# Modulated hybrid attention layer followed by a product-key expert layer

A Trainium2 kernel in Tile, and a series of changes to it. Each change is traced through the code, then its result is given.

The kernel builds the modulation vector `mod` from streamed `w_ada` parts, normalizes and shifts `x`, and projects it with three-product split-precision matmuls. A step loop over `items` issues the input and output projection matmuls on TensorE, while generators add rotary attention, gated linear attention and the residual. The second half ranks keys per head, writes expert gates densely for the first `DENSE` column blocks and by accumulating scatter into the DRAM tiles `spread` for the rest, and sums over `u` and `v` blocks in a loop over `j`. Pools with a few slots per tag rotate the weights, splits and PSUM banks. Dependencies tracked per tile order the engines, and `manual_schedule` holds the engines it names to the order of the code.

## The inputs

The reference program's inputs, by name, type and shape:

~~~text
x: float32 [1, 256, 2048]
c: float32 [1, 2048]
positions: int32 [1, 256]
w_ada: float32 [2048, 12288]
b_ada: float32 [12288]
norm1_g: float32 [2048]
w_in: float32 [2048, 6160]
gla_w_a2: float32 [16, 512]
gla_b_a: float32 [512]
gla_norm_g: float32 [128]
moba_q_norm_g: float32 [128]
moba_k_norm_g: float32 [128]
w_out: float32 [2048, 2048]
norm2_g: float32 [2048]
peer_w_q: float32 [2048, 2048]
peer_sub_keys: float32 [8, 2, 128, 128]
peer_u: float32 [16384, 2048]
peer_v: float32 [16384, 2048]
~~~

## The kernel

This version passes the check below. Parts that the changes do not touch are left out, as marked.

~~~python
import math
from contextlib import ExitStack
import numpy as np
import concourse.bass as bass
import concourse.tile as tile
from concourse import mybir
from concourse._compat import with_exitstack
F32 = mybir.dt.float32
F32R = mybir.dt.float32r
F16 = mybir.dt.float16
I32 = mybir.dt.int32
U32 = mybir.dt.uint32
AF = mybir.ActivationFunctionType
OP = mybir.AluOpType
AX = mybir.AxisListType
PSUM = bass.MemoryType.PSUM
D = 2048
T = 256
KB = D // 128
EPS = 1e-6
NJ = 128
GROUPS = ((0, 16), (16, 24), (40, 24))
DENSE = 64
HEAD = 4
AHEAD = 16
EARLY = 4
ATLAST = 1
ROOM = 8
IDLE = 1
START = 2
SPLITS = 3
LOADS = 7
EARLYX = 4
WFIRST = 5
WMORE = 2
ON_V = (121,)
ANGLES = 12
SMALL = 2
FIRST_COLS = ((0, 2), (16, 2), (2, 2), (18, 2))
FIRSTS = (7, 20, 41, 54)
ROPES = (65, 66, 69, 73)
ATTENDS = (76, 79, 79, 83, 85, 86)
GLA = 90
SILU = 98
GATE = 104
RESID = 111
LEAD = -30
SLOPE = 20
MORE = 42
GATE_SCALE = 4096.0
NEG = -3.0e38
MASKED = -1.0e30
# ... lines 53 to 63 left out
def hybrid_layer(ctx, tc, x, c, pos, w_ada0, w_ada, w_gate, b_cols, n1g, w_in, w_ga, wa2, ba, gla_g, q_g, k_g,
                 w_out, n2g, w_q, keys, u, v, out, dbg=None):
    nc = tc.nc
    V, S, G, P = nc.vector, nc.scalar, nc.gpsimd, nc.tensor
    consts = ctx.enter_context(tc.tile_pool(name="consts", bufs=1))
    hTp = ctx.enter_context(tc.tile_pool(name="hTp", bufs=4))
    dram = ctx.enter_context(tc.tile_pool(name="dram", bufs=1, space=bass.MemoryType.DRAM))
    ctx.enter_context(tc.manual_schedule(engines={mybir.EngineType.SP}))
    def dump(name, ap):
        if dbg and name in dbg:
            nc.sync.dma_start(out=dbg[name], in_=ap)
    def const(shape, dtype, name):
        return consts.tile(shape, dtype, name=name)
# ... lines 77 to 96 left out
    spread = [dram.tile([NJ - DENSE + 1, 128, 128], F32, name=f"spread{tt}") for tt in range(2)]
    def load(src, pool, width=2048):
        raw = pool.tile([128, width], F32, name="raw")
        if len(src.shape) == 3:
            nc.sync.dma_start(out=raw.rearrange("p (b n) -> p b n", b=src.shape[1]), in_=src)
        else:
            nc.sync.dma_start(out=raw, in_=src)
        return raw
    def rstd_of(pool, ss, n, width, tag):
        r = pool.tile([128, n], F32, name=tag, tag=tag)
        G.tensor_scalar(r, ss, 1.0 / width, EPS, op0=OP.mult, op1=OP.add)
        G.tensor_tensor(r, r, nhalf[:, :n], op=OP.pow)
        return r
    clock = {"PE": 0.0}
    def pe(out, lhs, rhs, **kw):
        clock["PE"] += rhs.free_size() / 1000 * (0.422 if rhs.dtype == F32R else 0.836)
        P.matmul(out, lhs, rhs, **kw)
    def mm3(ps, lh, ll, rh, rl, start, stop):
        pe(ps, lh, rh, start=start, stop=False)
        pe(ps, lh, rl, start=False, stop=False)
        pe(ps, ll, rh, start=False, stop=stop)
    sc = const([128, KB], F32, "sc")
    def ada_step(ch, b, acc, raw):
        for k in range(2):
            kb = 2 * b + k
            w = raw[:, 512 * k:512 * (k + 1)]
            if kb == 0:
                V.tensor_scalar(acc, w, sc[:, 0:1], None, op0=OP.mult)
            else:
                V.scalar_tensor_tensor(acc, w, sc[:, kb:kb + 1], acc, op0=OP.mult, op1=OP.add)
    def ada_end(ch, acc, ps):
        with tc.high_priority():
            mod_of(4 * ch, 4, acc, ps)
    def mod_of(m, n, acc, ps):
        for k in range(n):
            pe(ps[:, k:k + 1], acc[:, 128 * k:128 * (k + 1)], ones[:, 0:1], start=True, stop=True)
        V.tensor_tensor(mod[:, m:m + n], ps[:, 0:n], bcol[:, m:m + n], op=OP.add)
    def split_hi(r, pool=None, tag="hl"):
        t = (pool or hlp).tile([128, 2, 1024], F32R, name="hl", tag=tag)
        S.activation(t[:, 0], r, AF.Copy)
        return t
    def split_lo(r, t, eng):
        eng.tensor_tensor(t[:, 1], r, t[:, 0].bitcast(F32), op=OP.subtract)
        return t
    def split(r, eng):
        return split_lo(r, split_hi(r), eng)
    def shifted(k0, n, zT, which):
        full = w4([128, n, T], "full")
        for k in range(n):
            V.tensor_scalar(full[:, k], zT[:, k], acol[:, which, k0 + k:k0 + k + 1],
                            mod[:, 48 * which + k0 + k:48 * which + k0 + k + 1], op0=OP.mult, op1=OP.add)
        return full
    def hi_of(full, t=None, k0=0, n=4):
        if t is None:
            t = hTp.tile([128, 2, 4, T], F32R, name="hT")
        S.activation(t[:, 0, k0:k0 + n], full, AF.Copy)
        return t
    def lo_of(full, t, k0=0, n=4):
        V.tensor_tensor(t[:, 1, k0:k0 + n], full, t[:, 0, k0:k0 + n].bitcast(F32), op=OP.subtract)
        return t
    def a_cols(which, k0, n=4):
        V.scalar_tensor_tensor(acol[:, which, k0:k0 + n], mod[:, 48 * which + 16 + k0:48 * which + 16 + k0 + n],
                               1.0, ncol[:, which, k0:k0 + n], op0=OP.add, op1=OP.mult)
    front = ExitStack()
    pj = ctx.enter_context(tc.tile_pool(name="pj", bufs=1))
    rawp = ctx.enter_context(tc.tile_pool(name="rawp", bufs=6))
    hlp = ctx.enter_context(tc.tile_pool(name="hl1", bufs=4))
    adap = front.enter_context(tc.tile_pool(name="adap", bufs=3))
    c1 = front.enter_context(tc.tile_pool(name="c1", bufs=1))
    wk = front.enter_context(tc.tile_pool(name="wk", bufs=2))
    psA = front.enter_context(tc.tile_pool(name="psA", bufs=2, space=PSUM))
    def w4(shape, name, dtype=F32):
        return wk.tile(shape, dtype, name=name, tag="w4", bufs=3)
    def w2(shape, name, dtype=F32):
        return wk.tile(shape, dtype, name=name, tag="w2", bufs=3)
    def mm_ps(name="mm"):
        return psA.tile([128, 512], F32, name=name, tag="mm", bufs=3)
    def tp_ps(name="tp"):
        return psA.tile([128, 512], F32, name=name, tag="tp", bufs=2)
    def at_ps(name="at"):
        return psA.tile([128, 512], F32, name=name, tag="at", bufs=2)
    def big(name, slot):
        return pj.tile([128, 2048], F32, name=name, tag=f"pj{slot}")
    EN = mybir.EngineType
    ordered = ExitStack()
    ordered.enter_context(tc.manual_schedule(engines={EN.PE, EN.DVE, EN.Activation, EN.Pool}))
    def pair_of(name):
        t = hTp.tile([128, 2, 2048], F32, name=name, tag="x2", bufs=1)
        return [t[:, 0], t[:, 1]]
# ... lines 186 to 190 left out
    def ada_load():
        if ada["loaded"] < len(columns):
            g, b = columns[ada["loaded"]]
            m, n = groups[g]
            coming.append((load((w_ada0[g, b] if n == 2 else w_ada[m // 4, b]), adap, 1024), m, n, b))
            ada["loaded"] += 1
    def ada_op():
        if not coming:
            return
        raw, m, n, b = coming.pop(0)
        w, nk = 128 * n, 8 // n
        if b == 0:
            ada["acc"] = psA.tile([128, 512], F32, name="acc", tag="acc", bufs=1)
        acc = ada["acc"][:, 0:w]
        for k in range(nk):
            kb = nk * b + k
            part = raw[:, w * k:w * (k + 1)]
            if kb == 0:
                V.tensor_scalar(acc, part, sc[:, 0:1], None, op0=OP.mult)
            elif kb < KB - 1:
                V.scalar_tensor_tensor(acc, part, sc[:, kb:kb + 1], acc, op0=OP.mult, op1=OP.add)
            else:
                total = adap.tile([128, 512], F32, name="total", bufs=2)
                V.scalar_tensor_tensor(total[:, 0:w], part, sc[:, kb:kb + 1], acc, op0=OP.mult, op1=OP.add)
                due.append((m, n, total))
        ada["done"] += 1
        ada_load()
    def ada_ends():
        while due:
            m, n, total = due.pop(0)
            mod_of(m, n, total, tp_ps("ada_ps"))
    def ada_until(n):
        while ada["done"] < n:
            ada_op()
            if len(due) == 2:
                ada_ends()
        ada_ends()
# ... lines 228 to 235 left out
    def w_load():
        if len(raws) < len(weights_in):
            kind, q, n, i = weights_in[len(raws)][:4]
            raws.append(load(w_in[n, q, i] if kind == "in" else w_out[q, n, i // 2, i % 2], rawp, 1024))
    def w_split(eng=G):
        if len(parts) < len(weights_in):
            parts.append(split(raws[len(parts)], eng))
# ... lines 243 to 251 left out
    cmask = c1.tile([128, 128], F32, name="cmask")
    V.tensor_scalar(cmask, jp, 0.0, MASKED, op0=OP.is_gt, op1=OP.mult)
    low = c1.tile([128, 128], F32, name="low")
    V.tensor_scalar(low, jp, 0.0, 0.0625, op0=OP.is_ge, op1=OP.mult)
    V.memset(low[0:64, 64:128], 0.0)
    upp = c1.tile([128, 128], F32, name="upp")
    V.tensor_scalar(upp, jp, 0.0, 0.0625, op0=OP.is_lt, op1=OP.mult)
    V.memset(upp[64:128, 0:64], 0.0)
    allow = c1.tile([128, 128], U32, name="allow")
    V.tensor_scalar(allow, low, 0.0, None, op0=OP.is_gt)
    chunk_of = c1.tile([128, 2], F32, name="chunk_of")
# ... lines 263 to 265 left out
    ss = [wk.tile([128, 2], F32, name="ssh") for _ in range(2)]
# ... lines 267 to 272 left out
    for tt in range(2):
        V.tensor_tensor(ss[tt][:, 0:1], ss[tt][:, 0:1], ss[tt][:, 1:2], op=OP.add)
        for _ in range(2 - 2 * tt):
            ada_op()
        rs.append(rstd_of(wk, ss[tt][:, 0:1], 1, D, "rs"))
    for tt in range(2):
        S.activation(xs[tt], xs[tt], AF.Copy, scale=rs[tt])
    zTt = [hTp.tile([128, 2048], F32, name=name, tag="hT") for name in ("zTa", "zTb")]
    def turn_x(p2s):
        for p2 in p2s:
            ps = tp_ps()
            for k in range(2):
                for tt in range(2):
                    kb = 2 * p2 + k
                    P.transpose(ps[:, 256 * k + 128 * tt:256 * k + 128 * (tt + 1)], xs[tt][:, 128 * kb:128 * (kb + 1)], ident)
            S.activation(zTt[p2 // 4][:, 512 * (p2 % 4):512 * (p2 % 4 + 1)], ps, AF.Copy)
            yield
# ... lines 290 to 292 left out
        ada_op()
        if ada["done"] in (WFIRST, WFIRST + 1):
            w_load()
    h1 = [None] * 4
    def first_h(q, k0=0, n=4):
        ada_until(16 * q + 4 * (k0 + n))
        yield
        a_cols(0, 4 * q + k0, n)
        zT4 = zTt[q // 2][:, 1024 * (q % 2):1024 * (q % 2 + 1)].rearrange("p (k t) -> p k t", k=4)
        full = shifted(4 * q + k0, n, zT4[:, k0:k0 + n], 0)
        yield
        h1[q] = hi_of(full, h1[q], k0, n)
        yield
        lo_of(full, h1[q], k0, n)
    def run(gen):
        for _ in gen:
            pass
    for _ in range(WMORE):
        w_load()
    run(first_h(0, 0, 2))
    parts.append(split(raws[0], V))
    w_split()
    wa2t = c1.tile([32, 512], F32, name="wa2t")
    glag = c1.tile([128, 128], F32, name="glag")
    qkg = c1.tile([128, 2, 32], F32, name="qkg")
    qkcol = c1.tile([128, 2], F32, name="qkcol")
    wga = w2([128, KB * 16], "wga")
    while ada["done"] < 10:
        ada_op()
        w_load()
    nc.sync.dma_start(out=wga, in_=w_ga)
    gahl = c1.tile([128, 2, KB * 16], F32R, name="gahl")
    ga = c1.tile([128, 2, 16], F32, name="ga")
    def small_loads():
        D_ = nc.sync
        D_.dma_start(out=posi, in_=pos)
        S.activation(gahl[:, 0], wga, AF.Copy)
        yield
        V.tensor_copy(posf, posi)
        V.tensor_tensor(gahl[:, 1], wga, gahl[:, 0].bitcast(F32), op=OP.subtract)
        D_.dma_start(out=wa2t[0:16], in_=wa2)
        D_.dma_start(out=wa2t[16:17], in_=ba)
        for tt in range(2):
            G.tensor_scalar(ang[:, tt, 1], freq, posf[:, tt:tt + 1], None, op0=OP.mult)
        yield
        D_.dma_start(out=glag, in_=bass.AP(tensor=gla_g.tensor, offset=gla_g.offset, ap=[[0, 128], [1, 128]]))
        for i, g in enumerate((q_g, k_g)):
            D_.dma_start(out=qkg[:, i], in_=bass.AP(tensor=g.tensor, offset=g.offset, ap=[[0, 128], [1, 32]]))
            D_.dma_start(out=qkcol[:, i:i + 1], in_=bass.AP(tensor=g.tensor, offset=g.offset, ap=[[1, 128], [1, 1]]))
        yield
        D_.dma_start(out=ncol[:, 1], in_=n2g)
    cs = c1.tile([128, 2, 2, 16], F32, name="cs")
    tabs = c1.tile([128, 2, 2, 4, 16], F32, name="tabs")
    freq = c1.tile([128, 16], F32, name="freq")
    fr = np.power(np.float32(500000.0), -np.arange(16, dtype=np.float32) * np.float32(2.0 / 32))
    for i in range(16):
        G.memset(freq[:, i:i + 1], float(fr[i]))
    posf = c1.tile([128, 2], F32, name="posf")
    ang = c1.tile([128, 2, 2, 16], F32, name="ang")
    kk = c1.tile([128, 2, 2, 16], F32, name="kk")
    magic = 1.5 * 2.0 ** 23
    def reduce_by(a, k, period, bits, n):
        V.tensor_scalar(k, a, 1.0 / period, magic, op0=OP.mult, op1=OP.add)
        V.tensor_scalar(k, k, magic, None, op0=OP.subtract)
        for p in _pieces(period, bits, n):
            V.scalar_tensor_tensor(a, k, -p, a, op0=OP.mult, op1=OP.add)
    def angle_steps():
# ... lines 360 to 372 left out
        for i in range(2):
            for j, (c_, g_) in enumerate(((0, 0), (1, 1), (0, 1), (1, 0))):
                V.tensor_tensor(tabs[:, i, :, j], cs[:, :, c_], qkg[:, i:i + 1, 16 * g_:16 * (g_ + 1)].to_broadcast([128, 2, 16]), op=OP.mult)
            yield
        yield
    mq, mk, mv, gqk, gv, gg = [big(n, i) for i, n in enumerate(("mq", "mk", "mv", "gqk", "gv", "gg"))]
    held = {}
    def project(q, n, hf, group, part):
        first, last = (q, hf) == group[0], (q, hf) == group[-1]
        if first:
            held["ps"] = [mm_ps(), mm_ps()]
        pss = held["ps"]
        ks = range(2 * hf, 2 * hf + 2)
        for tt in range(2):
            for k in ks:
                ts, cs_ = slice(128 * tt, 128 * (tt + 1)), slice(512 * (k % 2), 512 * (k % 2 + 1))
                mm3(pss[tt], h1[q][:, 0, k, ts], h1[q][:, 1, k, ts], part[:, 0, cs_], part[:, 1, cs_],
                    first and k == ks[0], last and k == ks[1])
        if not last:
            return None
        pga = None
        if n == 7:
            pga = mm_ps("pga")
            rows = [(q_, k) for q_, hf_ in group for k in range(2 * hf_, 2 * hf_ + 2)]
            for tt in range(2):
                for q_, k in rows:
                    ts, cs_ = slice(128 * tt, 128 * (tt + 1)), slice(16 * (4 * q_ + k), 16 * (4 * q_ + k + 1))
                    mm3(pga[:, 16 * tt:16 * (tt + 1)], h1[q_][:, 0, k, ts], h1[q_][:, 1, k, ts], gahl[:, 0, cs_], gahl[:, 1, cs_],
                        (q_, k) == rows[0], (q_, k) == rows[-1])
        def after():
            for tt in range(2):
                o = (mq, mk, mv, gqk, gv, gg)[n // 2][:, 1024 * tt + 512 * (n % 2):1024 * tt + 512 * (n % 2 + 1)]
                if q == 0 and hf == 0:
                    S.activation(o, pss[tt], AF.Copy)
                else:
                    V.tensor_tensor(o, o, pss[tt], op=OP.add)
            if pga is not None:
                p3 = pga[:, 0:32].rearrange("p (t r) -> p t r", t=2)
                if q == 0 and hf == 0:
# ... lines 412 to 416 left out
    mixm = [hTp.tile([128, 2, 4, T], F32R, name="mixm", tag="hT") for _ in range(2)]
    scale = 128.0 ** -0.5
    def rope(tt, i):
# ... lines 420 to 424 left out
        ss8 = wk.tile([128, 8], F32, name="ss8")
# ... lines 426 to 448 left out
    def attend(tt, h0):
# ... lines 450 to 461 left out
        mx = wk.tile([128, nh], F32, name="mx")
        V.tensor_reduce(mx, sm, AX.X, OP.max, negate=True)
        yield
        den = wk.tile([128, nh], F32, name="den")
# ... lines 466 to 489 left out
    gaT = c1.tile([32, T], F32, name="gaT")
    V.memset(gaT, 1.0)
    mixg = []
    def gate_silu():
        for tt in range(2):
            g2 = gg[:, 1024 * tt:1024 * (tt + 1)]
            S.activation(g2, g2, AF.Silu)
        yield
        for tt in range(2):
            g3 = gg[:, 1024 * tt:1024 * (tt + 1)].rearrange("p (h d) -> p h d", h=8)
            V.tensor_tensor(g3, g3, glag[:, None, :].to_broadcast([128, 8, 128]), op=OP.mult)
            yield
    def gla():
# ... lines 503 to 558 left out
        decs = wk.tile([128, 2, 8], F32, name="dec")
# ... lines 560 to 569 left out
        def scores(tt, par):
            pa = at_ps("pa")
            qdT, kdT = gTT[:, 1024 * tt:1024 * tt + 512], gTT[:, 1024 * tt + 512:1024 * (tt + 1)]
            rows = slice(64 * par, 64 * par + 64)
            for h in range(4):
                cols = slice(128 * h, 128 * (h + 1))
                pe(pa[:, cols], kdT[rows, cols], qdT[rows, cols], start=True, stop=True)
            return pa
        def masked(tt, par, pa):
            am = quarter(tt, par)
            V.memset(am, 0.0)
            V.copy_predicated(am.rearrange("p (h l) -> p h l", h=4), allow[:, None, :].to_broadcast([128, 4, 128]),
                              pa.rearrange("p (h l) -> p h l", h=4))
        def update(cc):
            tt, trow = cc // 2, slice(64 * (cc % 2), 64 * (cc % 2 + 1))
            pup = tp_ps("pup")
            for hh in range(8):
                rows = slice(64 * (hh % 2), 64 * (hh % 2) + 64)
                pe(pup[rows, 128 * (hh // 2):128 * (hh // 2 + 1)], quarter(tt, 3)[trow, 64 * hh:64 * (hh + 1)],
                         gv[trow, 1024 * tt + 128 * hh:1024 * tt + 128 * (hh + 1)], start=True, stop=True)
            return pup
        def updated(cc, pup):
            for hp in range(4):
                hs, dc = slice(128 * hp, 128 * (hp + 1)), 2 * hp + cc % 2
                V.scalar_tensor_tensor(before[cc + 1][:, hs], before[cc][:, hs], decs[:, cc // 2, dc:dc + 1], pup[:, hs],
                                       op0=OP.mult, op1=OP.add)
# ... lines 596 to 607 left out
        def taken(tt, po_):
            oo = w4([128, 8, 128], "oo")
            sq = ges[tt][:, 0:1024].rearrange("p (h d) -> p h d", h=8)
            for par in range(2):
                o3 = po_[par].rearrange("p (h d) -> p h d", h=4)
                S.activation(oo.rearrange("p (h b) d -> p b h d", b=2)[:, par], o3, AF.Copy)
                S.activation(sq.rearrange("p (h b) d -> p b h d", b=2)[:, par], o3, AF.Square)
            return oo, sq
        def normed(tt, oo, sq):
            ss8 = wk.tile([128, 8], F32, name="ss8")
# ... lines 618 to 647 left out
        mixg.extend(hTp.tile([128, 2, 4, T], F32R, name="mixg", tag="hT") for _ in range(2))
# ... lines 649 to 671 left out
    ssx = c1.tile([128, 2, 4], F32, name="ssx")
    x2 = pair_of("x2")
    gate1 = []
    def gate_one():
        ada_until(96)
        gate1.append(big("gate1", 3))
        for q in range(4):
            dg = w2([128, 512], "dg")
# ... lines 680 to 682 left out
            ps = tp_ps("g1")
            pe(ps, ones, dg, start=True, stop=True)
            S.activation(gate1[0][:, 512 * q:512 * (q + 1)], ps, AF.Copy)
    def out_project(half, n, i, part):
        mix = (mixm, mixg)[half]
        ns = slice(512 * n, 512 * (n + 1))
        if i == 0:
            held["ps"] = [mm_ps(), mm_ps()]
        pss = held["ps"]
        for tt in range(2):
            for k in range(2):
                kb = 2 * i + k
                ts, cs_ = slice(128 * tt, 128 * (tt + 1)), slice(512 * k, 512 * (k + 1))
                mm3(pss[tt], mix[kb // 4][:, 0, kb % 4, ts], mix[kb // 4][:, 1, kb % 4, ts],
                    part[:, 0, cs_], part[:, 1, cs_], kb == 0, kb == 7)
        if i < 3:
            return None
        def after():
            for tt in range(2):
                t = x2[tt][:, ns]
                if half == 0:
                    S.activation(t, pss[tt], AF.Copy)
# ... lines 705 to 709 left out
            if half == 1:
                active.append(turned(n))
        return after
    def residual():
        for n in range(4):
            ns = slice(512 * n, 512 * (n + 1))
            xr = [w2([128, 512], "xr") for _ in range(2)]
            for tt in range(2):
# ... lines 718 to 724 left out
    def turned(n):
        if n % 2 == 0:
            z2.append(big("z2", n).rearrange("p (k t) -> p k t", k=8))
        yield
        yield
        for k2 in range(2):
            ps = tp_ps()
            for k in range(2):
                for tt in range(2):
                    kb = 4 * n + 2 * k2 + k
                    P.transpose(ps[:, 256 * k + 128 * tt:256 * k + 128 * (tt + 1)], x2[tt][:, 128 * kb:128 * (kb + 1)], ident)
            k0 = 4 * (n % 2) + 2 * k2
            S.activation(z2[n // 2][:, k0:k0 + 2], ps.rearrange("p (k t) -> p k t", k=2), AF.Copy)
# ... lines 738 to 740 left out
    begins += zip(ROPES, [rope(i % 2, i // 2) for i in range(4)])
    begins += zip(ATTENDS, [attend(*a) for a in ((0, 0), (0, 4), (1, 0), (1, 2), (1, 4), (1, 6))])
    active, after, at = [], None, 0
    while len(parts) < SPLITS:
        w_split()
    for step, it in enumerate(items):
        ada_ends()
        if it:
            while len(raws) < min(len(weights_in), at + LOADS):
                w_load()
            w_split(V if step in ON_V else G)
            nxt = (project if it[0] == "in" else out_project)(*it[1:], parts[at])
            at += 1
        else:
            nxt = None
        while coming and 1.456 * (len(raws) + ada["loaded"]) + LEAD < clock["PE"] + (SLOPE * step + MORE * max(0, step - 58)) / 100:
            ada_op()
        if after:
            after()
        after = nxt
        active += [g for at_, g in begins if at_ == step]
        active = [g for g in active if next(g, g) is not g]
    if after:
        after()
# ... lines 765 to 772 left out
    rs = []
    for tt in range(2):
        ss1 = wk.tile([128, 1], F32, name="ss")
        V.tensor_reduce(ss1, ssx[:, tt], AX.X, OP.add)
        rs.append(rstd_of(wk, ss1, 1, D, "rs"))
    ada_op()
    ada_ends()
    dg = w2([128, T], "dg")
    for tt in range(2):
        V.tensor_scalar(dg[:, 128 * tt:128 * (tt + 1)], ident, rs[tt], None, op0=OP.mult)
    rows = at_ps("rows")
    pe(rows[:, 0:T], ones, dg, start=True, stop=True)
    h2 = []
    for q in range(4):
        ada_until(112 + 16 * q)
        a_cols(1, 4 * q)
        full = w4([128, 4, T], "full")
        t = hTp.tile([128, 2, 4, T], F32R, name="hT")
        for k in range(4):
# ... lines 792 to 795 left out
        for k in range(4):
            kb = 4 * q + k
            V.scalar_tensor_tensor(t[:, 1, k], full[:, k], mod[:, 48 + kb:49 + kb], t[:, 0, k].bitcast(F32),
                                   op0=OP.add, op1=OP.subtract)
        h2.append(t)
    ordered.close()
    dump("mod", mod[:, 0:80])
    if dbg:
        for tt in range(2):
            dump(f"x2_{tt}", x2[tt])
        for q in range(4):
            dump(f"h2_{q}", h2[q].bitcast(F32))
    zeros = w4([128, 1024], "zeros")
    G.memset(zeros, 0.0)
    blank = []
    for tt in range(2):
        flat = spread[tt].rearrange("j i t -> (j i t)").rearrange("(p r n) -> p r n", p=128, n=832)
        blank += [(flat[:, r], zeros[:, 0:832]) for r in range(10)]
    def blank_out():
        if blank:
            o, i = blank.pop(0)
            nc.sync.dma_start(out=o, in_=i)
    idx = const([128, 2, T], F16, "idx")
    ghl = const([128, T, 2], F16, "ghl")
    sel = selt[:, 0:768].rearrange("p (a b c) -> p a b c", a=2, b=3)
    tv = [selt[:, 1024 + 128 * tt:1152 + 128 * tt].rearrange("p (h k) -> p h k", h=8) for tt in range(2)]
    def q_head(h, mid=None):
        qt = adap.tile([128, 2, T], F32, name="qt", tag="raw")
        order = [(cc, hf) for hf in range(2) for cc in range(2)] if h == 0 else [(cc, hf) for cc in range(2) for hf in range(2)]
        parts, pq = {}, {}
        for cc, hf in order:
            if h == 0 or hf == 0:
                for f in ((hf,) if h == 0 else range(2)):
                    if h > 0:
                        blank_out()
                    parts[cc, f] = split(load(w_q[2 * h + cc, f], rawp, 1024), (G, V)[cc * f])
            if hf == 0:
                pq[cc] = mm_ps("pq")
        runs = [(cc, 4 * i) for i in range(4) for cc in range(2)] if h == 0 else [(cc, 4 * i) for cc in range(2) for i in range(4)]
        for cc, k0 in runs:
            for kb in range(k0, k0 + 4):
                pt_ = parts[cc, kb // 8]
                cs_ = slice(128 * (kb % 8), 128 * (kb % 8 + 1))
                hq = h2[kb // 4]
                mm3(pq[cc][:, 0:T], pt_[:, 0, cs_], pt_[:, 1, cs_], hq[:, 0, kb % 4], hq[:, 1, kb % 4], kb == 0, kb == KB - 1)
            if mid and (cc, k0) == (0, 4):
                mid()
            if k0 == 12:
                S.activation(qt[:, cc], pq[cc][:, 0:T], AF.Copy)
        return qt
    def top_k(h, qt, pair):
        ipos, indf = pair
        for tt in range(2):
            ps = at_ps("sps")
            for cc in range(2):
                P.matmul(ps[:, 128 * cc:128 * (cc + 1)], qt[:, cc, 128 * tt:128 * (tt + 1)],
                         ktile[:, 128 * (2 * h + cc):128 * (2 * h + cc + 1)], start=True, stop=True)
            tk = w4([128, 3, 256], "tk")
            sv = tk[:, 0].rearrange("p (c k) -> p c k", c=2)
            sr = tk[:, 1].rearrange("p (c k) -> p c k", c=2)
# ... lines 856 to 859 left out
            val = wk.tile([128, 2, 16], F32, name="val")
            ind = wk.tile([128, 2, 16], U32, name="ind")
# ... lines 862 to 878 left out
    def pick(h, pair):
        ipos, indf = pair
        rc = selt[:, 1664:1792].bitcast(U32).rearrange("p (a k) -> p a k", a=2)
        flat = ipos.rearrange("p t h k -> p (t h k)")
        V.tensor_scalar(rc[:, 0], flat, 3, None, op0=OP.logical_shift_right)
        V.tensor_scalar(rc[:, 1], flat, 7, None, op0=OP.bitwise_and)
        ab = selt[:, 1792:2048].rearrange("p (a k) -> p a k", a=4)
        V.tensor_copy(ab[:, 0:2], rc)
        row, col, t0, t1 = (ab[:, i] for i in range(4))
        V.scalar_tensor_tensor(t0, row, 9.0, col, op0=OP.is_ge, op1=OP.mult)
        V.tensor_scalar(t1, row, 1.0, 8.0, op0=OP.is_equal, op1=OP.mult)
        V.tensor_tensor(row, row, t0, op=OP.add)
        V.tensor_tensor(col, col, t0, op=OP.subtract)
        V.tensor_scalar(row, row, 1.0, 0.0, op0=OP.subtract, op1=OP.max)
        V.tensor_tensor(col, col, t1, op=OP.add)
        eqs = []
        for tt in range(2):
            for cc in range(2):
                eq = w2([128, 2, 16, 16], "eq")
                V.tensor_tensor(eq, ab[:, cc, 32 * tt:32 * (tt + 1)].rearrange("p (h k) -> p h k", h=2)[:, :, :, None].to_broadcast([128, 2, 16, 16]),
                                io16[:, None, None, :].to_broadcast([128, 2, 16, 16]), op=OP.is_equal)
                G.tensor_tensor(eq, eq, indf[:, tt, cc, :, None, :].to_broadcast([128, 2, 16, 16]), op=OP.mult)
                eqs.append((eq, sel[:, tt, cc, 16 * h:16 * (h + 2)].rearrange("p (h k) -> p h k", h=2)))
        return eqs
    def picked(eqs):
        for eq, o in eqs:
            V.tensor_reduce(o, eq, AX.X, OP.add)
    gels = [big(f"gel{i}", i).rearrange("p (j t) -> p j t", j=8) for i in range(2)]
    def gel_of(j):
        return gels[j % AHEAD // 8][:, j % 8]
    def u_half(j, hf):
        return split(load(u[j, :, 1024 * hf:1024 * (hf + 1)], rawp, 1024), G if j < EARLY else V)
    def u_steps(j, place, parts=None):
        pa = place("pa")
        for kb in range(KB):
            if kb % 8 == 0:
                part = parts[kb // 8] if parts else u_half(j, kb // 8)
            cs_ = slice(128 * (kb % 8), 128 * (kb % 8 + 1))
            hq = h2[kb // 4]
            mm3(pa[:, 0:T], part[:, 0, cs_], part[:, 1, cs_], hq[:, 0, kb % 4], hq[:, 1, kb % 4], kb == 0, kb == KB - 1)
            if kb == KB - 1:
                S.activation(gel_of(j), pa[:, 0:T], AF.Gelu)
            if kb % 2:
                yield
    def u_block(j, place, parts=None):
        for _ in u_steps(j, place, parts):
            pass
    def u_wide(j, pa, parts):
        for kb in range(KB):
            part, cs_ = parts[kb // 8], slice(128 * (kb % 8), 128 * (kb % 8 + 1))
            hq = h2[kb // 4]
            if kb == KB - 1:
                pe(pa[:, 0:T], part[:, 1, cs_], hq[:, 0, kb % 4], start=False, stop=False)
            pe(pa.rearrange("p (s t) -> p s t", s=2), part[:, 0, cs_], hq[:, :, kb % 4], start=kb == 0, stop=kb == KB - 1)
            if kb < KB - 1:
                pe(pa[:, 0:T], part[:, 1, cs_], hq[:, 0, kb % 4], start=False, stop=False)
        def add():
            both = dk.tile([128, T], F32, name="both", bufs=1)
            V.tensor_copy(both, pa[:, 0:T])
            V.tensor_tensor(both, both, pa[:, T:2 * T], op=OP.add)
            S.activation(gel_of(j), both, AF.Gelu)
        return add
    kept = dram.tile([2, 128, 2048], F32, name="kept")
    ctx.enter_context(tc.manual_schedule(engines={mybir.EngineType.PE}))
    qts, pair, eqs = {0: q_head(0)}, None, []
    def rank(h):
        nonlocal pair, eqs
        if h % 2 == 0:
            b0 = 1280 + 192 * (h // 2 % 2)
            pair = (selt[:, b0:b0 + 64].bitcast(U32).rearrange("p (t h k) -> p t h k", t=2, h=2),
                    selt[:, b0 + 64:b0 + 192].rearrange("p (t c h k) -> p t c h k", t=2, c=2, h=2))
        top_k(h, qts.pop(h), pair)
        picked(eqs)
        eqs = pick(h - 1, pair) if h % 2 else []
    for h in range(8):
        early = h < min(ROOM, 7)
        if h < 7:
            qts[h + 1] = q_head(h + 1, (lambda: rank(h)) if early else None)
        else:
            for j in range(ATLAST):
                u_block(j, mm_ps)
        if h == 1:
            for tt in range(2):
                nc.sync.dma_start(out=kept[tt], in_=x2[tt])
        if not early:
            rank(h)
    picked(eqs)
    for j in range(ATLAST, EARLY):
        u_block(j, mm_ps)
    for tt in range(2):
        ex = wk.tile([128, 8, 16], F32, name="ex")
        V.tensor_tensor(ex, tv[tt], tv[tt][:, :, 0:1].to_broadcast([128, 8, 16]), op=OP.subtract)
        S.activation(ex, ex, AF.Exp)
        den = wk.tile([128, 8], F32, name="ss8")
        V.tensor_reduce(den, ex, AX.X, OP.add)
        V.reciprocal(den, den)
        V.tensor_tensor(sel[:, tt, 2].rearrange("p (h k) -> p h k", h=8), ex,
                        den[:, :, None].to_broadcast([128, 8, 16]), op=OP.mult)
        jm = wk.tile([128, 128], F32, name="jm")
        G.tensor_scalar(jm, sel[:, tt, 1], float(DENSE - 1), 0.0, op0=OP.subtract, op1=OP.max)
        ip = wk.tile([128, 128], F32, name="ip")
# ... lines 980 to 992 left out
    gp = ctx.enter_context(tc.tile_pool(name="gp", bufs=1, reuse_waits="tile"))
    dk = ctx.enter_context(tc.tile_pool(name="dk", bufs=2, reuse_waits="tile"))
    psU = ctx.enter_context(tc.tile_pool(name="psU", bufs=1, space=PSUM, reuse_waits="tile"))
    own = [(0, 0), (1, 0), (1, 1), (2, 0), (3, 0), (3, 1)]
    banks = ["out%d%d" % o for o in own[:2]] + ["A", "rot"] + ["out%d%d" % o for o in own[2:]]
    def bank(tag, name=None, shape=(128, 512)):
        return psU.tile(list(shape), F32, name=name or tag, tag=tag)
    group_of = [n for n, (_, nj) in enumerate(GROUPS) for _ in range(nj)]
    gates = {}
    def gates_of(n):
        if n not in gates:
            if n % 2:
                gates[n] = [(0, 16, hTp.tile([128, 16, T], F32, name="G", tag="x2", bufs=1)),
                            (16, 8, pj.tile([128, 8, T], F32, name="G", tag="pj5"))]
            else:
                gates[n] = [(0, 24, gp.tile([128, 24, T], F32, name="G", tag="G"))]
        return gates[n]
    def gate_of(j):
        n = group_of[j]
        k = j - GROUPS[n][0]
        return next(t[:, k - k0] for k0, nk, t in gates_of(n) if k0 <= k < k0 + nk)
    def g_hot(n, t0, nt):
        j0, nj = GROUPS[n]
        eqj = dk.tile([128, nt, nj], F16, name="eqj")
        V.tensor_tensor(eqj, io128[:, None, j0:j0 + nj].to_broadcast([128, nt, nj]),
                        idx[:, 1, t0:t0 + nt, None].to_broadcast([128, nt, nj]), op=OP.is_equal)
        p2 = dk.tile([128, nt, 2, nj], F16, name="p2")
        V.tensor_tensor(p2, eqj[:, :, None, :].to_broadcast([128, nt, 2, nj]),
                        ghl[:, t0:t0 + nt, :, None].to_broadcast([128, nt, 2, nj]), op=OP.mult)
        p1 = []
        for t8 in range(nt // 8):
            p1.append(dk.tile([128, 8, 128], F16, name="p1"))
            V.tensor_tensor(p1[-1], io128[:, None, :].to_broadcast([128, 8, 128]),
                            idx[:, 0, t0 + 8 * t8:t0 + 8 * (t8 + 1), None].to_broadcast([128, 8, 128]), op=OP.is_equal)
        return n, t0, nt, p1, p2
    def g_mm(hot, tag):
        n, t0, nt, p1, p2 = hot
        pg = bank(tag, "pg", (128, nt, 2, GROUPS[n][1]))
        for t in range(nt):
            P.matmul(pg[:, t].rearrange("p s j -> p (s j)"), p1[t // 8][:, t % 8], p2[:, t].rearrange("p s j -> p (s j)"),
                     start=True, stop=True)
        return n, t0, nt, pg
    def g_sum(n, t0, nt, pg):
        for k0, nk, t in gates_of(n):
            nk = min(nk, GROUPS[n][1] - k0)
            if nk > 0:
                V.tensor_reduce(t[:, 0:nk, t0:t0 + nt], pg[:, :, :, k0:k0 + nk].rearrange("p t s j -> p j t s"), AX.X, OP.add)
    for k in range(128):
        for tt in range(2):
            flat = spread[tt].rearrange("j i (t o) -> (j i t) o", o=1)
            G.indirect_dma_start(flat, bass.IndirectOffsetOnAxis(ap=place[:, tt, k:k + 1], axis=0), worth[:, tt, k:k + 1], None,
                                 compute_op=OP.add)
    for t in banks:
        bank(t)
    gates_of(0)
    def rest():
        for j in range(EARLY, AHEAD - 1):
            yield from u_steps(j, lambda name: bank(("A", "out30")[j % 2], name))
    steps, total, done = rest(), 8 * (AHEAD - 1 - EARLY), 0
    for ch in range(16):
        g_sum(*g_mm(g_hot(0, 16 * ch, 16), ("rot", "out31")[ch % 2]))
        while done < total * (ch + 1) // 16:
            next(steps)
            done += 1
    parts, wts, pending, ring = {}, {}, None, []
    def gate_load(j):
        if DENSE <= j < NJ:
            if not ring:
                ring.append(hTp.tile([128, 16, T], F32, name="ring", tag="x2", bufs=1))
            for tt in range(2):
                nc.sync.dma_start(out=ring[0][:, j % 16, 128 * tt:128 * (tt + 1)], in_=spread[tt][j - DENSE + 1])
    def v_hi(j, hf):
        raw = load(v[j, :, 1024 * hf:1024 * (hf + 1)], rawp, 1024)
        parts[j, hf] = split_hi(raw, *((pj, f"pj{2 + (2 * j + hf) % 3}") if j < NJ - 1 else ()))
        return raw
    def weights(j, raw):
        wf = dk.tile([128, T], F32, name="wf")
        if j < DENSE:
            V.scalar_tensor_tensor(wf, gel_of(j), 1.0 / GATE_SCALE, gate_of(j), op0=OP.mult, op1=OP.mult)
        else:
            V.tensor_tensor(wf, gel_of(j), ring[0][:, j % 16], op=OP.mult)
        wt = dk.tile([128, 2, T], F32R, name="wt")
        S.activation(wt[:, 0], wf, AF.Copy)
        split_lo(raw, parts[j, 0], V)
        V.tensor_tensor(wt[:, 1], wf, wt[:, 0].bitcast(F32), op=OP.subtract)
        wts[j] = wt
    calls = {}
    for n in range(1, len(GROUPS)):
        nt = 8 if GROUPS[n][1] > 16 else 16
        todo = [(n, t0, nt) for t0 in range(0, T, nt)]
        steps = list(range(GROUPS[n - 1][0], GROUPS[n][0] - 1))
        if n == 1:
            todo = todo[HEAD:]
        for i, step in enumerate(steps):
            calls[step] = todo[len(todo) * i // len(steps):len(todo) * (i + 1) // len(steps)]
            assert len(calls[step]) <= 2
    light = [j for j in range(14, NJ - 20) if len(calls.get(j, ())) < 2]
    ada_at = {light[i * len(light) // 32]: i for i in range(32)}
    def pieces(step):
        c = calls.get(step, [])
        return [(lambda a=a: g_hot(*a)) for a in c] + [None] * (2 - len(c))
# ... lines 1094 to 1096 left out
    for o in own:
        pout[o] = bank("out%d%d" % o)
    order = [(0, 1), (0, 0), (1, 0), (2, 1), (1, 1), (2, 0), (3, 0), (3, 1)]
    accs = dk.tile([128, 1024], F32, name="accs", bufs=1)
    for o in order:
        if o not in pout:
            acc[o] = accs[:, 512 * len(acc):512 * (len(acc) + 1)]
    first, second = pieces(0)
    pending, later = g_mm(first(), "rot"), second and second()
    ctx.enter_context(tc.manual_schedule(engines={mybir.EngineType.DVE, mybir.EngineType.Activation}))
    ups = {}
    def u_prep(j):
        if j < NJ:
            ups[j] = [u_half(j, hf) for hf in range(2)]
    u_prep(AHEAD - 1)
    weights(0, v_hi(0, 0))
    for j in range(NJ - 1):
        gate_load(j + 4)
        raws = [v_hi(j, 1)]
        u_prep(j + AHEAD)
        if j + 2 < NJ:
            raws.append(v_hi(j + 1, 0))
        added = None
        if j + AHEAD - 1 < NJ and j >= GROUPS[-1][0]:
            added = u_wide(j + AHEAD - 1, bank("A"), ups.pop(j + AHEAD - 1))
        elif j + AHEAD - 1 < NJ:
            u_block(j + AHEAD - 1, lambda name: bank("A", name), ups.pop(j + AHEAD - 1))
        first, second = pieces(j + 1)
        if pending:
            g_sum(*pending)
            pending = None
        if j - 1 in ada_at and ada_at[j - 1] % 8 == 7:
            ada_end(20 + ada_at[j - 1] // 8, ada["acc"], bank("rot", "ada_ps"))
        q = j - (NJ - 14)
        if j == NJ - 16:
            last = gp.tile([128, 3, 2048], F32, name="back", tag="G")
            back, gate2 = [last[:, 0], last[:, 1]], last[:, 2]
            for tt in range(2):
                nc.sync.dma_start(out=back[tt], in_=kept[tt])
        if 0 <= q < 4:
            dg = dk.tile([128, 512], F32, name="ada_acc", bufs=1)
            for k in range(4):
                V.tensor_scalar(dg[:, 128 * k:128 * (k + 1)], ident, mod[:, 80 + 4 * q + k:81 + 4 * q + k], None, op0=OP.mult)
            ps = bank("A", "g2")
            P.matmul(ps, ones, dg, start=True, stop=True)
            S.activation(gate2[:, 512 * q:512 * (q + 1)], ps, AF.Copy)
        split_lo(raws[0], parts[j, 1], V)
        if added:
            added()
        hot = first and first()
        wt = wts.pop(j)
        for i, (n, tt) in enumerate(order):
            js = [(j, wt)] if j < NJ - 2 else [(j, wt), (j + 1, wts[j + 1])]
            if (n, tt) in pout:
                ps, st, sp = pout[n, tt], j == 0, j == NJ - 2
            else:
                ps, st, sp = bank("rot"), True, True
            rs, ts = slice(512 * (n % 2), 512 * (n % 2 + 1)), slice(128 * tt, 128 * (tt + 1))
            for j_, w_ in js:
                pt_ = parts[j_, n // 2]
                mm3(ps, w_[:, 0, ts], w_[:, 1, ts], pt_[:, 0, rs], pt_[:, 1, rs], st and j_ == j, sp and j_ == js[-1][0])
            if (n, tt) in acc:
                if j == 0:
                    V.tensor_copy(acc[n, tt], ps)
                else:
                    V.tensor_tensor(acc[n, tt], acc[n, tt], ps, op=OP.add)
            if j == NJ - 2:
                ns = slice(512 * n, 512 * (n + 1))
                if i % 4 == 0:
                    fin = big("fin", i // 4)
# ... lines 1167 to 1185 left out
        if j in ada_at:
            n, b = divmod(ada_at[j], 8)
            if b == 0:
                ada["acc"] = dk.tile([128, 512], F32, name="ada_acc", bufs=1)
# ... lines 1190 to 1220 left out
def kernel(**inputs):
# ... lines 1222 to 1225 left out
    for name, a in layout(inputs).items():
        arrays[f"in_{name}_dram"] = a
        args.append(nc.dram_tensor(f"in_{name}_dram", a.shape, mybir.dt.from_np(a.dtype), kind="ExternalInput").ap())
    args.append(nc.dram_tensor("out_0_dram", (T, D), F32, kind="ExternalOutput").ap())
# ... lines 1230 to 1234 left out
~~~

## The check

Each version is built for the chip and then run in the instruction-level simulator with its race detector on. The run must end, and the outputs must be finite and agree with the reference within bounds. A version can fail by a data race (a PSUM bank conflict among them), a semaphore race, a deadlock, NaN or inf, wrong values, a read of memory that it has not written, or a refusal by the build. The simulator fills memory that was never written with NaN and refuses most reads of bytes that still belong to an earlier tile. Tile gives a tile its slot at its first write; tiles of one tag take their slots in the order in which the code first writes them, while other ready work may be reordered; a deadlock over slots is found when the kernel is built.

## Change 1, to the kernel above

~~~diff
--- before.py
+++ after.py
@@ -19,8 +19,8 @@
 KB = D // 128
 EPS = 1e-6
 NJ = 128
-GROUPS = ((0, 16), (16, 24), (40, 24))
-DENSE = 64
+GROUPS = ((0, 16), (16, 24))
+DENSE = 40
 HEAD = 4
 AHEAD = 16
 EARLY = 4
@@ -805,16 +805,6 @@
             dump(f"x2_{tt}", x2[tt])
         for q in range(4):
             dump(f"h2_{q}", h2[q].bitcast(F32))
-    zeros = w4([128, 1024], "zeros")
-    G.memset(zeros, 0.0)
-    blank = []
-    for tt in range(2):
-        flat = spread[tt].rearrange("j i t -> (j i t)").rearrange("(p r n) -> p r n", p=128, n=832)
-        blank += [(flat[:, r], zeros[:, 0:832]) for r in range(10)]
-    def blank_out():
-        if blank:
-            o, i = blank.pop(0)
-            nc.sync.dma_start(out=o, in_=i)
     idx = const([128, 2, T], F16, "idx")
     ghl = const([128, T, 2], F16, "ghl")
     sel = selt[:, 0:768].rearrange("p (a b c) -> p a b c", a=2, b=3)
@@ -826,8 +816,6 @@
         for cc, hf in order:
             if h == 0 or hf == 0:
                 for f in ((hf,) if h == 0 else range(2)):
-                    if h > 0:
-                        blank_out()
                     parts[cc, f] = split(load(w_q[2 * h + cc, f], rawp, 1024), (G, V)[cc * f])
             if hf == 0:
                 pq[cc] = mm_ps("pq")
@@ -923,22 +911,18 @@
     def u_block(j, place, parts=None):
         for _ in u_steps(j, place, parts):
             pass
-    def u_wide(j, pa, parts):
-        for kb in range(KB):
-            part, cs_ = parts[kb // 8], slice(128 * (kb % 8), 128 * (kb % 8 + 1))
-            hq = h2[kb // 4]
-            if kb == KB - 1:
-                pe(pa[:, 0:T], part[:, 1, cs_], hq[:, 0, kb % 4], start=False, stop=False)
-            pe(pa.rearrange("p (s t) -> p s t", s=2), part[:, 0, cs_], hq[:, :, kb % 4], start=kb == 0, stop=kb == KB - 1)
-            if kb < KB - 1:
-                pe(pa[:, 0:T], part[:, 1, cs_], hq[:, 0, kb % 4], start=False, stop=False)
-        def add():
-            both = dk.tile([128, T], F32, name="both", bufs=1)
-            V.tensor_copy(both, pa[:, 0:T])
-            V.tensor_tensor(both, both, pa[:, T:2 * T], op=OP.add)
-            S.activation(gel_of(j), both, AF.Gelu)
-        return add
     kept = dram.tile([2, 128, 2048], F32, name="kept")
+    zeros = w4([128, 1024], "zeros")
+    G.memset(zeros, 0.0)
+    blank = []
+    for tt in range(2):
+        flat = spread[tt].rearrange("j i t -> (j i t)").rearrange("(p r n) -> p r n", p=128, n=712)
+        blank += [(flat[:, 4 * r:4 * r + 4], zeros[:, None, 0:712].to_broadcast([128, 4, 712])) for r in range(4)]
+    def blank_out(n):
+        for _ in range(n):
+            if blank:
+                o, i = blank.pop(0)
+                nc.sync.dma_start(out=o, in_=i)
     ctx.enter_context(tc.manual_schedule(engines={mybir.EngineType.PE}))
     qts, pair, eqs = {0: q_head(0)}, None, []
     def rank(h):
@@ -952,6 +936,7 @@
         eqs = pick(h - 1, pair) if h % 2 else []
     for h in range(8):
         early = h < min(ROOM, 7)
+        blank_out(2)
         if h < 7:
             qts[h + 1] = q_head(h + 1, (lambda: rank(h)) if early else None)
         else:
@@ -1037,11 +1022,12 @@
             nk = min(nk, GROUPS[n][1] - k0)
             if nk > 0:
                 V.tensor_reduce(t[:, 0:nk, t0:t0 + nt], pg[:, :, :, k0:k0 + nk].rearrange("p t s j -> p j t s"), AX.X, OP.add)
-    for k in range(128):
+    for h in range(8):
         for tt in range(2):
             flat = spread[tt].rearrange("j i (t o) -> (j i t) o", o=1)
-            G.indirect_dma_start(flat, bass.IndirectOffsetOnAxis(ap=place[:, tt, k:k + 1], axis=0), worth[:, tt, k:k + 1], None,
-                                 compute_op=OP.add)
+            for k in range(16 * h, 16 * (h + 1)):
+                G.indirect_dma_start(flat, bass.IndirectOffsetOnAxis(ap=place[:, tt, k:k + 1], axis=0), worth[:, tt, k:k + 1], None,
+                                     compute_op=OP.add)
     for t in banks:
         bank(t)
     gates_of(0)
@@ -1054,13 +1040,12 @@
         while done < total * (ch + 1) // 16:
             next(steps)
             done += 1
-    parts, wts, pending, ring = {}, {}, None, []
+    parts, wts, pending, dense = {}, {}, None, {}
     def gate_load(j):
         if DENSE <= j < NJ:
-            if not ring:
-                ring.append(hTp.tile([128, 16, T], F32, name="ring", tag="x2", bufs=1))
+            dense[j] = dk.tile([128, T], F32, name="gt", bufs=4)
             for tt in range(2):
-                nc.sync.dma_start(out=ring[0][:, j % 16, 128 * tt:128 * (tt + 1)], in_=spread[tt][j - DENSE + 1])
+                nc.sync.dma_start(out=dense[j][:, 128 * tt:128 * (tt + 1)], in_=spread[tt][j - DENSE + 1])
     def v_hi(j, hf):
         raw = load(v[j, :, 1024 * hf:1024 * (hf + 1)], rawp, 1024)
         parts[j, hf] = split_hi(raw, *((pj, f"pj{2 + (2 * j + hf) % 3}") if j < NJ - 1 else ()))
@@ -1070,7 +1055,7 @@
         if j < DENSE:
             V.scalar_tensor_tensor(wf, gel_of(j), 1.0 / GATE_SCALE, gate_of(j), op0=OP.mult, op1=OP.mult)
         else:
-            V.tensor_tensor(wf, gel_of(j), ring[0][:, j % 16], op=OP.mult)
+            V.tensor_tensor(wf, gel_of(j), dense.pop(j), op=OP.mult)
         wt = dk.tile([128, 2, T], F32R, name="wt")
         S.activation(wt[:, 0], wf, AF.Copy)
         split_lo(raw, parts[j, 0], V)
@@ -1111,15 +1096,12 @@
     u_prep(AHEAD - 1)
     weights(0, v_hi(0, 0))
     for j in range(NJ - 1):
-        gate_load(j + 4)
+        gate_load(j + 3)
         raws = [v_hi(j, 1)]
         u_prep(j + AHEAD)
         if j + 2 < NJ:
             raws.append(v_hi(j + 1, 0))
-        added = None
-        if j + AHEAD - 1 < NJ and j >= GROUPS[-1][0]:
-            added = u_wide(j + AHEAD - 1, bank("A"), ups.pop(j + AHEAD - 1))
-        elif j + AHEAD - 1 < NJ:
+        if j + AHEAD - 1 < NJ:
             u_block(j + AHEAD - 1, lambda name: bank("A", name), ups.pop(j + AHEAD - 1))
         first, second = pieces(j + 1)
         if pending:
@@ -1141,8 +1123,6 @@
             P.matmul(ps, ones, dg, start=True, stop=True)
             S.activation(gate2[:, 512 * q:512 * (q + 1)], ps, AF.Copy)
         split_lo(raws[0], parts[j, 1], V)
-        if added:
-            added()
         hot = first and first()
         wt = wts.pop(j)
         for i, (n, tt) in enumerate(order):
~~~

The change drops the third entry of `GROUPS`, sets `DENSE` to 40, zeroes `spread` in eight larger DMAs, replaces `ring` with four `gt` slots, removes `u_wide` and reorders the scatters by head. Two things are to be checked: whether the `blank` DMAs cover all of `spread` from a live `zeros` before any scatter, and whether each `gt` tile gets its slot without deadlock and keeps it until `weights` reads it.

Each `spread` tile has NJ - DENSE + 1 = 89 rows of 128 × 128, or 1,458,176 elements, which is 128 × 16 × 712. One `blank` entry takes four of the 16 `r` rows, `range(4)` takes all of them, and two `tt` give eight entries. `blank_out(2)` pops the last at h = 3, and the scatters stand after that loop. They access the same tiles, so they wait for the fills. `zeros` is set before its first reader and keeps one of three `w4` slots until its eighth, leaving two for the `tk` tiles. All of `spread` is zero before any addition.

`gate_load(j + 3)` creates tile j + 3 at the top of trip j. `weights` for block j, up to NJ - 2, needs `parts[j, 0]`, made by `v_hi` in trip j - 1, and `wt = wts.pop(j)` in trip j needs its result, so `dense.pop(j)` falls between. Tile j + 4 is written in trip j + 1, after that reader. Four slots therefore hold tiles j to j + 3. The reader's own loads stand earlier on SP, so no circle forms, and rows 1 to 88 are all in range.

Verdict: it passes the check.

Result: the version passed the check.

## Change 2, to the kernel above

~~~diff
--- before.py
+++ after.py
@@ -826,8 +826,6 @@
         for cc, hf in order:
             if h == 0 or hf == 0:
                 for f in ((hf,) if h == 0 else range(2)):
-                    if h > 0:
-                        blank_out()
                     parts[cc, f] = split(load(w_q[2 * h + cc, f], rawp, 1024), (G, V)[cc * f])
             if hf == 0:
                 pq[cc] = mm_ps("pq")
~~~

The change deletes the `blank_out()` call that `q_head` makes before each weight load for heads after the first. Two things are to be checked: whether every byte of `spread` is written before an `indirect_dma_start` with `compute_op=OP.add` or a `gate_load` reads it, and whether `zeros` gives up its `w4` slot in time for the `tk` tiles of `top_k`.

The two `spread` tiles have NJ - DENSE + 1 = 65 rows of 128 × 128, or 1,064,960 elements each. `blank` lists 20 DMAs of 128 × 832 elements that together fill both. These DMAs start inside `blank_out`, and the deleted lines are its call, so the list stays full. The scatters then run with `compute_op=OP.add`, and the Trainium skill ("DMA: Bandwidth & Descriptors") states that an accumulate reads its destination. Memory never written is NaN, NaN plus a `worth` is NaN, and elements that no scatter addresses stay NaN.

At j = 60, `gate_load(j + 4)` reads row 64 - DENSE + 1 = 1 of `spread[0]`, a 128 × 128 block without one finite number, into `ring`, which `weights` multiplies into `wf`. On a chip the sums would start from whatever HBM held.

`zeros` is still written by `G.memset`. With no DMA reading it, that is its last access, so its `w4` slot is free for the `tk` tiles at once. This place holds. The unfilled `spread` decides.

Verdict: it produces NaN or inf.

Result: the version produced NaN or inf.

~~~text
NonfiniteError: spread0_85 has 16384 nan elements, 100%
~~~

## Change 3, to the kernel above

This one passes the check and is taken as given; a later change starts from it.

~~~diff
--- before.py
+++ after.py
@@ -296,7 +296,6 @@
     h1 = [None] * 4
     def first_h(q, k0=0, n=4):
         ada_until(16 * q + 4 * (k0 + n))
-        yield
         a_cols(0, 4 * q + k0, n)
         zT4 = zTt[q // 2][:, 1024 * (q % 2):1024 * (q % 2 + 1)].rearrange("p (k t) -> p k t", k=4)
         full = shifted(4 * q + k0, n, zT4[:, k0:k0 + n], 0)
@@ -340,7 +339,11 @@
             D_.dma_start(out=qkg[:, i], in_=bass.AP(tensor=g.tensor, offset=g.offset, ap=[[0, 128], [1, 32]]))
             D_.dma_start(out=qkcol[:, i:i + 1], in_=bass.AP(tensor=g.tensor, offset=g.offset, ap=[[1, 128], [1, 1]]))
         yield
+        D_.dma_start(out=ccol, in_=c)
         D_.dma_start(out=ncol[:, 1], in_=n2g)
+        yield
+        yield
+        S.activation(sc, ccol, AF.Silu)
     cs = c1.tile([128, 2, 2, 16], F32, name="cs")
     tabs = c1.tile([128, 2, 2, 4, 16], F32, name="tabs")
     freq = c1.tile([128, 16], F32, name="freq")
@@ -383,8 +386,8 @@
             held["ps"] = [mm_ps(), mm_ps()]
         pss = held["ps"]
         ks = range(2 * hf, 2 * hf + 2)
-        for tt in range(2):
-            for k in ks:
+        for k in ks:
+            for tt in range(2):
                 ts, cs_ = slice(128 * tt, 128 * (tt + 1)), slice(512 * (k % 2), 512 * (k % 2 + 1))
                 mm3(pss[tt], h1[q][:, 0, k, ts], h1[q][:, 1, k, ts], part[:, 0, cs_], part[:, 1, cs_],
                     first and k == ks[0], last and k == ks[1])
~~~

## Change 4, on top of change 1

~~~diff
--- before.py
+++ after.py
@@ -1026,8 +1026,10 @@
         for tt in range(2):
             flat = spread[tt].rearrange("j i (t o) -> (j i t) o", o=1)
             for k in range(16 * h, 16 * (h + 1)):
-                G.indirect_dma_start(flat, bass.IndirectOffsetOnAxis(ap=place[:, tt, k:k + 1], axis=0), worth[:, tt, k:k + 1], None,
-                                     compute_op=OP.add)
+                nd = G.indirect_dma_start(flat, bass.IndirectOffsetOnAxis(ap=place[:, tt, k:k + 1], axis=0), worth[:, tt, k:k + 1], None,
+                                     compute_op=OP.add).ins
+                tc.add_to_no_dep_group(f"s{h}{tt}", nd)
+                tc.declare_no_dep(nd, group=f"s{h}{tt}", reason="one head's places differ")
     for t in banks:
         bank(t)
     gates_of(0)
~~~

The change puts the sixteen scatters of each head and each `tt` into a group whose members are declared free of dependencies on one another. Two things are to be checked: whether the sixteen `place` entries of one token in one head address different elements of `spread[tt]`, rows clamped to 0 included, and whether scatters of different groups, the `blank` writes and the `gate_load` reads all stay ordered.

`spread` is laid out as [row, i, t], and `jm` subtracts DENSE - 1 = 39 and clamps at 0. Two pairs of one token with the same first index and second indices 5 and 30 both get row 0, so they share one element. Each scatter also names all of `flat`, 1,458,176 elements, as its destination, with offsets known only at run time, and `OP.add` makes it read the elements that it adds to. Scatters k = 0 and k = 1 of the first group leave the Pool queue back to back, and `declare_no_dep` has removed the wait between them.

The Trainium skill ("DMA: Bandwidth & Descriptors") states that sharing a queue and an engine does not order a later read behind an earlier write. The read of `spread[0]` by k = 1 is therefore unordered against the write by k = 0, which is a data race. Additions lost in row 0 go unread, since `gate_load` takes rows 1 to 88, but the race stands.

Group names carry `h` and `tt`, so scatters of different heads are not declared free of dependencies on one another. The `blank` writes and `gate_load` reads belong to no group.

Verdict: it fails with a data race.

Result: the version failed with a data race.

~~~text
RaceCondition: Single-core race (core 0)
READ(spread0_85) without proper synchronization with prior op WRITE(spread0_85) that updates DMASW0_49 to 16, but this READ only waited on DMASW0_49 >= 0. Both are SDMA packets (numbered per (queue, engine) ring, over the whole run, in the order their producers registered them): prior is packet #0 on SWDGE queue 0 (qPoolDynamic) engine 6; current is packet #1 on SWDGE queue 0 (qPoolDynamic) engine 6: same ring (engine 6), but no packet from #0 up to (not including) #1 carries DMB, and a bit on the later packet itself orders nothing before it. Remedy: DMB on the earlier packet (or one between t [cut]
[cut]
~~~

## Change 5, on top of change 3

~~~diff
--- before.py
+++ after.py
@@ -296,6 +296,7 @@
     h1 = [None] * 4
     def first_h(q, k0=0, n=4):
         ada_until(16 * q + 4 * (k0 + n))
+        yield
         a_cols(0, 4 * q + k0, n)
         zT4 = zTt[q // 2][:, 1024 * (q % 2):1024 * (q % 2 + 1)].rearrange("p (k t) -> p k t", k=4)
         full = shifted(4 * q + k0, n, zT4[:, k0:k0 + n], 0)
@@ -339,11 +340,7 @@
             D_.dma_start(out=qkg[:, i], in_=bass.AP(tensor=g.tensor, offset=g.offset, ap=[[0, 128], [1, 32]]))
             D_.dma_start(out=qkcol[:, i:i + 1], in_=bass.AP(tensor=g.tensor, offset=g.offset, ap=[[1, 128], [1, 1]]))
         yield
-        D_.dma_start(out=ccol, in_=c)
         D_.dma_start(out=ncol[:, 1], in_=n2g)
-        yield
-        yield
-        S.activation(sc, ccol, AF.Silu)
     cs = c1.tile([128, 2, 2, 16], F32, name="cs")
     tabs = c1.tile([128, 2, 2, 4, 16], F32, name="tabs")
     freq = c1.tile([128, 16], F32, name="freq")
@@ -692,9 +689,9 @@
         if i == 0:
             held["ps"] = [mm_ps(), mm_ps()]
         pss = held["ps"]
-        for tt in range(2):
-            for k in range(2):
-                kb = 2 * i + k
+        for k in range(2):
+            kb = 2 * i + k
+            for tt in range(2):
                 ts, cs_ = slice(128 * tt, 128 * (tt + 1)), slice(512 * k, 512 * (k + 1))
                 mm3(pss[tt], mix[kb // 4][:, 0, kb % 4, ts], mix[kb // 4][:, 1, kb % 4, ts],
                     part[:, 0, cs_], part[:, 1, cs_], kb == 0, kb == 7)
@@ -747,7 +744,6 @@
     while len(parts) < SPLITS:
         w_split()
     for step, it in enumerate(items):
-        ada_ends()
         if it:
             while len(raws) < min(len(weights_in), at + LOADS):
                 w_load()
~~~

The change restores the `yield` in `first_h`, takes the `ccol` load and `sc` activation out of `small_loads`, swaps the loops in `out_project`, and drops `ada_ends()` from the step loop. Two things are to be checked: whether the alternating accumulation groups in `pss` keep their partial sums, and whether `due` never holds a `total` whose slot a later `ada_op` needs before `mod_of` reads it.

`pss[0]` and `pss[1]` each fill one 2 KiB bank, and for each `tt` the index `kb` still rises from 0 to 7, so start and stop fall on the same matmuls. The partial sums stay apart.

A four-column group takes KB / nk = 16 / 2 = 8 `ada_op` calls and appends one `total` to `due`. After `ada_until(64)` in `first_h(3)`, the next call that empties `due` is `ada_until(96)` in `gate_one`. A projecting step adds 2.59 and 0.20, and after step 58 another 0.42, to the pacing bound against 1.456 for its weight load, so about 0.9 and then 1.2 calls pass per step. Between steps 54 and `GATE = 104`, calls 72, 80 and 88 each want a `total`, with two slots.

DVE stops at the third, so the `after()` adds behind it never run. The three `mm` slots then hold the previous group's pair and the new `pss[0]`, and PE stops in `project` at the fourth matmul, the first write of `pss[1]`. The `mod_of` matmuls that would release a `total` are traced later on PE. Both engines keep traced order, so the circle closes.

Verdict: it deadlocks.

Result: the version deadlocked.

~~~text
DeadlockException: Deadlock detected!
Tile mm_2469 (needed by I-2473, InstMatmult from kernel.py::113) is waiting for a slot of tag 'mm' (without tag= or offset=, a tile's tag is its name) of pool 'psA' (bufs=3); all of that tag's slots are held by mm_2329, mm_2330, mm_2468.
Tile total_2483 (needed by I-2484, InstTensorScalarPtr from kernel.py::214) is waiting for a slot of tag 'total' (without tag= or offset=, a tile's tag is its name) of pool 'adap' (bufs=2); all of that tag's slots are held by total_2060, total_2231.
Tile hl_2505 (needed by I-2506, InstActivation from kernel.py::136) is waiting for a slot of tag 'hl' (without tag= or offset=, a tile's tag is its name) of pool 'hl1' (bufs=4); all of that tag's slots are held by hl_2372, hl_2402, hl_2429, hl_2465.
[cut]
~~~

## Change 6, to the kernel above

~~~diff
--- before.py
+++ after.py
@@ -689,9 +689,9 @@
         if i == 0:
             held["ps"] = [mm_ps(), mm_ps()]
         pss = held["ps"]
-        for tt in range(2):
-            for k in range(2):
-                kb = 2 * i + k
+        for k in range(2):
+            kb = 2 * i + k
+            for tt in range(2):
                 ts, cs_ = slice(128 * tt, 128 * (tt + 1)), slice(512 * k, 512 * (k + 1))
                 mm3(pss[tt], mix[kb // 4][:, 0, kb % 4, ts], mix[kb // 4][:, 1, kb % 4, ts],
                     part[:, 0, cs_], part[:, 1, cs_], kb == 0, kb == 7)
@@ -744,7 +744,6 @@
     while len(parts) < SPLITS:
         w_split()
     for step, it in enumerate(items):
-        ada_ends()
         if it:
             while len(raws) < min(len(weights_in), at + LOADS):
                 w_load()
@@ -776,7 +775,6 @@
         V.tensor_reduce(ss1, ssx[:, tt], AX.X, OP.add)
         rs.append(rstd_of(wk, ss1, 1, D, "rs"))
     ada_op()
-    ada_ends()
     dg = w2([128, T], "dg")
     for tt in range(2):
         V.tensor_scalar(dg[:, 128 * tt:128 * (tt + 1)], ident, rs[tt], None, op0=OP.mult)
~~~

The change swaps the `tt` and `k` loops in `out_project` and removes two `ada_ends()` calls, one at the head of the step loop and one after the final `ada_op()`. Two things are to be checked: whether the two `total` slots suffice for every entry waiting in `due`, and whether each column of `mod` is written by `mod_of` before `a_cols`, `shifted` or `gate_one` uses it.

`total` has bufs=2, and each entry of `due` holds one until the `pe` calls of `mod_of` have read it. In the step loop `ada_op` appends an entry every eight calls once the groups have four columns, and without `ada_ends()` only `ada_until` drains them. From `ada_until(64)` in `first_h(3)` to `ada_until(96)` in `gate_one` lie completions at 72, 80 and 88, among others, and the pacing `while`, at about one call per projecting step, reaches the third inside the loop.

There DVE waits for a `total` slot. Behind it stand the adds of `after()`, which free the previous group's two `mm` slots. PE has put `pss[0]` of the next `project` group in the third slot, issues its six matmuls, and waits at the seventh, the first write of `pss[1]`. The `mod_of` matmuls are traced behind that one. DVE waits for PE and PE for DVE: a deadlock.

The columns of `mod` are safe in code order: `first_h`, `gate_one` and the `h2` loop call `ada_until` before using them, and it ends with `ada_ends()`. This covers the second removed call through `ada_until(112 + 16 * q)`. The slots decide.

Verdict: it deadlocks.

Result: the version deadlocked.

~~~text
DeadlockException: Deadlock detected!
Tile mm_2469 (needed by I-2476, InstMatmult from kernel.py::113) is waiting for a slot of tag 'mm' (without tag= or offset=, a tile's tag is its name) of pool 'psA' (bufs=3); all of that tag's slots are held by mm_2329, mm_2330, mm_2468.
Tile total_2483 (needed by I-2484, InstTensorScalarPtr from kernel.py::214) is waiting for a slot of tag 'total' (without tag= or offset=, a tile's tag is its name) of pool 'adap' (bufs=2); all of that tag's slots are held by total_2060, total_2231.
Tile hl_2505 (needed by I-2506, InstActivation from kernel.py::136) is waiting for a slot of tag 'hl' (without tag= or offset=, a tile's tag is its name) of pool 'hl1' (bufs=4); all of that tag's slots are held by hl_2372, hl_2402, hl_2429, hl_2465.
[cut]
~~~
